# A change to a kernel

A Trainium2 kernel in raw Bass. Each change is traced through the code before it is run; then its result is given, and at the end why.

## The inputs

From the reference program:

~~~python
D_MODEL = 1024
BATCH = 1
SEQ = 256
DEPTH = 1
MEM_LEN = 256
MEM_HEADS = 4
MEM_HEAD_DIM = D_MODEL // MEM_HEADS
A_HEADS = 8
A_HEAD_DIM = 64
A_WIDTH = A_HEADS * A_HEAD_DIM
MOBA_BLOCK = 256
MOBA_TOPK = 3
B_HEADS = 4
B_QK_DIM = 64
B_V_DIM = 2 * B_QK_DIM
B_QK_WIDTH = B_HEADS * 2 * B_QK_DIM
B_WIDTH = B_HEADS * B_V_DIM
MIX_WIDTH = A_WIDTH + B_WIDTH
IN_WIDTH = 3 * A_WIDTH + 2 * B_QK_WIDTH + B_WIDTH
IN_SPLITS = [A_WIDTH, 2 * A_WIDTH, 3 * A_WIDTH, 3 * A_WIDTH + B_QK_WIDTH, 3 * A_WIDTH + 2 * B_QK_WIDTH]
N_ATT_HEADS = A_HEADS + B_HEADS
REL_BUCKETS = 32
REL_MAX_DIST = 128
D_FF = -(-8 * D_MODEL // (3 * 256)) * 256
Q_BLOCK = 128
EPS = 1e-6
NEG_INF = -1e30
DEPTH_2 = 2
N_A = DEPTH_2 // 2
N_B = DEPTH_2 - N_A
N_MEM = 256
HEAD_DIM = 64
RWKV_HEADS = 12
RWKV_DIM = RWKV_HEADS * HEAD_DIM
MEM_DIM = MEM_HEADS * HEAD_DIM
MIX_WIDTH_2 = RWKV_DIM + MEM_DIM
DECAY_LORA = 64
AAA_LORA = 64
MV_LORA = 32
GATE_LORA = 128
A_IN = RWKV_IN + MEM_DIM
MLA_HEADS = 12
def setup_inputs(seed=0):
    out = dict(first_inputs(seed))
    for name, value in second_inputs(seed + 1).items():
        if name != "x":
            out[name + "_2"] = value
    return out
def setup_inputs(seed=0):
    import zlib
    import numpy as np
    out = dict(_drawn_inputs(seed))
    spreads = {}
    factors = {'moba_out_g': 3.377,
     'diff_subln_g': 3.821,
     'cross_norm_g': 8.0,
     'mem_norm_g': 8.0,
     'ffn_norm_g': 3.448,
     'mem_norm_g_2': 8.0,
     'a_norm1_g_2': 2.951,
     'a_aaa_bias_2': 3.092,
     'a_lnx_g_2': 6.161,
     'a_lnx_b_2': 4.619,
     'a_norm2_g_2': 3.496,
     'kv_norm_g_2': 8.0,
     'kv_latent_g_2': 8.0,
     'b_norm1_g_2': 8.0,
     'b_q_norm_g_2': 8.0,
     'b_norm2_g_2': 4.796,
     'final_norm_g_2': 2.857}
    for name, (base, spread) in spreads.items():
        noise = np.random.default_rng([zlib.crc32(name.encode()), seed]).standard_normal(out[name].shape)
        drawn = base * np.exp(spread * noise) if base else spread * noise
        out[name] = __import__('jax').numpy.asarray(drawn.astype(out[name].dtype))
    for name, factor in factors.items():
        out[name] = (out[name] * factor).astype(out[name].dtype)
    return out
~~~

## The kernel

This version passes the check below. Parts that the changes do not touch are left out, as marked.

~~~python
import math
import numpy as np
import concourse.bass as bass
from concourse import mybir
F32 = mybir.dt.float32
F32R = mybir.dt.float32r
I32 = mybir.dt.int32
ACT = mybir.ActivationFunctionType
ALU = mybir.AluOpType
AX = mybir.AxisListType
P = 128
S = 256
NT = S // P
D = 1024
KT = D // P
FF = 2816
NPAIR = FF // 256
KB = 1024
NEG = -1e30
HUGE = 3e38
EPS = 1e-6
LNX_EPS = 64e-5
RING = 4
UNIT = 2048
# ... lines 25 to 30 left out
LEVELS = 5
# ... lines 32 to 36 left out
class Signal:
    def __init__(self, nc, name, step=1, **stages):
        self.sem, self.step = nc.alloc_semaphore(name), step
        self.first, self.count, at = {}, stages, 0
        for stage, n in stages.items():
            self.first[stage] = at
            at += n
    def at(self, stage, n):
        assert 0 <= n < self.count[stage], (stage, n)
        return self.sem, self.step * (self.first[stage] + n + 1)
    def all(self, stage):
        return self.at(stage, self.count[stage] - 1)
# ... lines 49 to 51 left out
    def at(self, chain, n):
        return self.chains[chain].at("all", n)
    def all(self, chain):
        return self.chains[chain].all("all")
    def of(self, chain):
        return self.chains[chain].sem
class Steps:
    def __init__(self, nc, engine, name):
        self.engine, self.sem, self.n = engine, nc.alloc_semaphore(name), 0
    def mark(self, instruction):
        instruction.then_inc(self.sem, 1)
        self.n += 1
        return self.n
    def so_far(self):
        return self.sem, self.n
JOBS = {}
# ... lines 68 to 90 left out
JOBS["kvu0"] = ("kv_w_up_2", 2, 0, 1024, (0, 1, 2, 3))
JOBS["kvu1"] = ("kv_w_up_2", 2, 1024, 512, (0, 1))
for _g, _w in ((0, 512), (1, 512), (2, 128)):
    JOBS[f"bq{_g}"] = ("b_q_up_2", 4, 512 * _g, _w, (0, 1))
for _g in range(2):
# ... lines 96 to 102 stand in the diff
    units, of = [], {}
    for name, job in JOBS.items():
        of[name] = []
# ... lines 106 to 119 left out
        w, nk, c0, width, _ = job
# ... lines 121 to 128 left out
GAINS = {n: (i, name, w) for i, (n, name, w) in enumerate((
    ("lambda", "diff_lambda", 256), ("moba", "moba_out_g", 512), ("sub", "diff_subln_g", P), ("lat", "kv_latent_g_2", 256),
    ("q", "b_q_norm_g_2", 512)))}
# ... lines 132 to 138 stand in the diff
    return channels.rearrange("p k (u t) -> p k u t", t=P)
def backwards(channels):
    return by_tile(channels)[:, :, :, ::-1]
LATENT_TURNS = [("k", 0, 2), ("k", 1, 7), ("k", 2, 2), ("k", 3, 4), ("k", 4, 2), ("k", 5, 5), ("q", 0, 4), ("q", 1, 2), ("q", 2, 5),
# ... lines 143 to 148 left out
class Kernel:
    def __init__(self, nc, t, out_dram, total_units):
        self.nc, self.t, self.out_dram = nc, t, out_dram
        self.units, self.of = schedule()
# ... lines 153 to 155 left out
    def signals(self):
# ... lines 157 to 161 left out
        self.loaded = [nc.alloc_semaphore(f"weights_loaded_{s}") for s in range(RING)]
        self.first_loaded = nc.alloc_semaphore("first_half_loaded")
        self.first_hi = nc.alloc_semaphore("first_half_hi")
        self.first_lo = nc.alloc_semaphore("first_half_lo")
        self.hi_done = nc.alloc_semaphore("weights_hi")
        self.lo_done = nc.alloc_semaphore("weights_lo")
        self.used = nc.alloc_semaphore("weights_used")
        self.io_x = nc.alloc_semaphore("x_loaded")
        self.io_mem = [nc.alloc_semaphore(f"mem_loaded_{n}") for n in range(2)]
        self.io_vectors = nc.alloc_semaphore("vectors_loaded")
        self.io_mix = nc.alloc_semaphore("first_gain_loaded")
        self.io_gain_rows = nc.alloc_semaphore("gain_rows_loaded")
        self.io_table = nc.alloc_semaphore("bias_table_loaded")
        self.io_lines = nc.alloc_semaphore("bias_lines_written")
        self.io_bias = {tag: nc.alloc_semaphore(f"bias_loaded_{tag}") for tag in ("a", "b")}
        self.io_const = nc.alloc_semaphore("constants_loaded")
        self.io_lora = nc.alloc_semaphore("lora_loaded")
        self.io_out = nc.alloc_semaphore("output_stored")
        self.io_gain = [nc.alloc_semaphore(f"gain_loaded_{b}") for b in range(2)]
        self.dve = Steps(nc, nc.vector, "dve_steps")
# ... lines 182 to 206 stand in the diff
        self.ch_hi = Signal(nc, "channels_hi", **turns)
        self.ch_lo = Signal(nc, "channels_lo", **turns)
        self.x_gained = Signal(nc, "channels_gained", mix=4, mem=4, mem2=4)
        self.x_kept = Signal(nc, "residual_kept", mix=4)
        rows = [n for n, j in JOBS.items() if len(j) == 5 and n not in RESIDUAL and n not in BY_CHANNELS and n[:3] != "ain"]
        self.tok0 = Signal(nc, "first_token_tile", **{n: 1 for n in rows})
# ... lines 213 to 220 stand in the diff
        self.raw_made = Signal(nc, "raw_channels", ain=11)
        each = {f"ff{n}": NPAIR for n in range(3)}
        self.gate_made = Signal(nc, "gates_made", **each)
        self.gate_scaled = Signal(nc, "gates_scaled", **each)
        self.up_scaled = Signal(nc, "values_scaled", **each)
        self.silu = Signal(nc, "silu", **each)
        self.hidden = Signal(nc, "hidden", **each)
        self.hid_hi = Signal(nc, "hidden_hi", **each)
        self.hid_lo = Signal(nc, "hidden_lo", **each)
# ... lines 230 to 247 left out
    def rw_signals(self):
# ... lines 249 to 259 left out
        both = 2 * LEVELS
# ... lines 261 to 289 left out
    def sb(self, name, shape, dtype=F32):
        return self.nc.alloc_sbuf_tensor(name, shape, dtype)
    def work(self, name, kb, shape, dtype=F32):
        size = 4 * int(np.prod(shape[1:]))
        assert kb * KB + size <= self.arena_size, (name, kb * KB + size, self.arena_size)
        return self.nc.alloc_sbuf_tensor_at(name, shape, dtype, offset=int(self.arena + kb * KB))
    def memory(self):
# ... lines 297 to 302 left out
        self.x, self.xn = self.sb("x", [P, KT, S]), self.sb("xn", [P, NT, D])
        at = nc.sbuf_base + (-nc.sbuf_base) % 64
# ... lines 305 to 311 left out
        self.gcols, self.gn1 = self.sb("gain_columns", [P, KT * len(CHANNEL_GAINS)]), self.sb("gain_columns_n1", [P, KT])
        self.R = self.sb("inverse_rms_rows", [P, 2, S])
        self.ones, self.mean_col = self.sb("ones", [P, P]), self.sb("mean_column", [P, 2])
        self.ch_ms, self.ch_rstd = self.sb("channel_mean_squares", [P, 8, 4]), self.sb("channel_inverse_rms", [P, 8, 4])
        self.ident, self.minus_half = self.sb("ident", [P, P]), self.sb("minus_half", [P, 16])
# ... lines 317 to 322 stand in the diff
        self.same_head, self.centring = self.sb("same_head", [P, P]), self.sb("centring", [P, P])
        self.lnx_eps, self.unit = self.sb("lnx_eps", [P, 1]), self.sb("unit", [P, C])
        self.omk, self.omm = self.sb("one_less_k_a", [P, RWB]), self.sb("one_less_mu", [P, SHB])
        self.middle = self.sb("middle_of_decays", [P, 2])
# ... lines 327 to 331 left out
        work = self.work
# ... lines 333 to 336 left out
        self.bank = [nc.alloc_psum_tensor(f"bank{b}", [P, 512], F32)[:, :] for b in range(8)]
# ... lines 338 to 352 left out
        self.OC = {n: (work(f"{n}_channels_hi", kb, [P, KT, S], F32R), work(f"{n}_channels_lo", kb + 8, [P, KT, S], F32R))
                   for n, kb in (("mixed", 64), ("bmix", 33))}
# ... lines 355 to 361 stand in the diff
        self.cross_kT = work("cross_kT", 8, [P, KT, S])
# ... lines 363 to 365 left out
        self.mk_rows = [work(f"mem_k_rows_{n}", 64 + 2 * n, [P, NT, S]) for n in range(2)]
# ... lines 367 to 373 stand in the diff
        self.sh, self.qmT = work("shifted", 48, [P, SHB, S]), work("memory_queries", 94, [P, 2, S])
        self.kk, self.lr = work("removal_key", 68, [P, RWB, S]), work("learning_rate", 74, [P, RWB, S])
# ... lines 376 to 405 left out
    def job_rows(self, name, tok):
        _, _, c0, width, _ = JOBS[name]
# ... lines 408 to 425 left out
    def turned_blocks(self, stage, n):
        m = TURNS[stage][n][2]
        blocks = self.bank[self.turn_bank(stage, n)][:, 0:m * P].rearrange("p (k t) -> p k t", k=m)
        return blocks[:, :, ::-1] if stage == "mixed" and n < 2 else blocks
    def gain_cols(self, name, b=None):
        c0 = CHANNEL_GAINS[name][0]
        return self.gcols[:, c0:c0 + KT] if b is None else self.gcols[:, c0 + b:c0 + b + 1]
# ... lines 433 to 438 left out
    def rstd_cols(self, stage):
        if stage in ROW_NORMS:
            return self.row_rstd[:, ROW_NORMS.index(stage), :]
        return self.ch_rstd[:, CH_NORMS.index(stage), 0:2]
# ... lines 443 to 454 left out
    def in_turn(self, tag, i):
        n, step, _ = ATTENTIONS[tag]
# ... lines 457 to 481 left out
        at, w = {"a": (0, 64), "b": (512, P), "c": (0, 256), "l": (0, 64)}.get(tag, (RW, 64))
# ... lines 483 to 485 left out
    def exps(self, tag, j):
        n, step, _, _, total, _ = self.attention(tag)
# ... lines 488 to 499 left out
    def latent_heads(self, n):
        which, pair, _ = LATENT_TURNS[n]
        return (self.k96 if which == "k" else self.q96)[:, 2 * pair:2 * pair + 2, :]
    def scale_of(self, tag):
        return {"c": 0.0625, "l": float(QK) ** -0.5}.get(tag, 0.125)
    def col(self, name, b):
# ... lines 506 to 512 stand in the diff
    COL_OF[_n] = ROWS_LOADED
# ... lines 514 to 542 left out
def tensor_program(k):
    nc, PE, bank, ident = k.nc, k.nc.tensor, k.bank, k.ident[:, :]
    def matmul(out, lhs, rhs, start, stop):
        return nc.tensor.matmul(out, lhs, rhs, start=start, stop=stop)
    def warm(n, b):
        for _ in range(n):
            nc.tensor.transpose(bank[b][:, 0:P], ident, ident)
    def turns(stage, groups, *after):
        for sem, value in after:
# ... lines 552 to 561 left out
        if (stage, n, low) not in known:
# ... lines 563 to 565 left out
        if (stage, part, kk, low) not in known:
            known.add((stage, part, kk, low))
            PE.wait_ge(*(k.x_lo if low else k.x_hi).at(stage, KT * part + kk))
    PASSES = ((0, k.w_hi), (0, k.w_lo), (1, k.w_hi))
    def product(name, i, x, turned=None, split=None):
        u, k0, n = k.of[name][i]
        _, _, _, _, _, width, pitch = k.units[u]
        banks, first, final = JOBS[name][4], i == 0, i == len(k.of[name]) - 1
        s, segs = u % RING, [(c, min(512, width - c)) for c in range(0, width, 512)]
        PE.wait_ge(k.hi_done, u + 1)
        for tok in range(NT):
# ... lines 577 to 591 left out
    def first_pass(n, kks, p_, x, start=False, final=False):
        low, w = PASSES[p_]
# ... lines 594 to 616 left out
        first_pass(1, range(4), 1, x, final=True).then_inc(k.used, 1)
# ... lines 618 to 620 left out
    def channel_block(out, u, cols, k0, n, pitch, x, start, stop, turned=None, split=None):
        s = u % RING
        for p_, (low, w) in enumerate(PASSES):
# ... lines 624 to 634 left out
        _, _, _, _, _, width, pitch = k.units[u]
        first, final, tiles = i == 0, i == len(k.of[name]) - 1, width // P
# ... lines 637 to 649 left out
    def mean_squares(stage):
        PE.wait_ge(*k.sums.all(stage))
        for j in range(2 if stage == "n1" else 1):
            for tok in range(NT):
                c = 2 * j + tok
                m = matmul(bank[7][:, c:c + 1], k.R[:, j, tok * P:(tok + 1) * P], k.mean_col[:, 0:1], True, True)
        m.then_inc(k.ms.sem, 1)
# ... lines 657 to 670 left out
    def heads_turned(stage, blocks, banks=(4, 5, 6, 7), freed=()):
# ... lines 672 to 807 left out
        for tok in range(NT):
# ... lines 809 to 852 left out
    def feed_forward(n):
        name, stage = f"ff{n}", f"ffn{n}"
        def gates_and_values(pair, i):
            u, k0, nk = k.of[name][2 * pair + i]
            par = pair % 2
            PE.wait_ge(k.lo_done, u + 1)
            for j in range(2):
                for c in range(2):
                    m = channel_block(bank[2 * par + j][:, c * S:(c + 1) * S], u, 256 * j + P * c, k0, nk, 512, X,
                                      i == 0 and c == 0, i == c == 1, split=(stage, 0))
                if i == 1 and j == 0:
                    m.then_inc(k.gate_made.sem, 1)
# ... lines 865 to 872 stand in the diff
                for p_ in (0, 2, 1):
                    low, w = PASSES[p_]
                    if p_:
                        PE.wait_ge(*(k.hid_lo.at(name, pair) if low else (k.lo_done, u + 1)))
# ... lines 877 to 880 left out
                m.then_inc(k.used, 1)
                return
            PE.wait_ge(k.lo_done, u + 1)
            PE.wait_ge(*k.hid_hi.at(name, pair))
            for m_ in range(KT):
                for p_, (low, w) in enumerate(PASSES):
                    if m_ == 0 and low:
                        PE.wait_ge(*k.hid_lo.at(name, pair))
# ... lines 889 to 895 left out
        for pair in range(NPAIR):
# ... lines 897 to 912 left out
    def way_part(name, i, tiles, kks, start, final=False, ready=None):
        u, k0, _ = k.of[name][i]
# ... lines 915 to 954 left out
        which, pair, b = LATENT_TURNS[n]
        for sem, value in freed:
            PE.wait_ge(sem, value)
        rows = k.kcat if which == "k" else k.qr
        for j, (h, tok) in enumerate((h, tok) for h in (2 * pair, 2 * pair + 1) for tok in range(NT)):
# ... lines 960 to 986 left out
    def way_out(kk, blocks, first=False, final=False):
        i, at = divmod(kk, 4)
# ... lines 989 to 1012 left out
    def latent_attention():
        _, _, spans, off, total, _ = k.attention("l")
# ... lines 1015 to 1047 left out
        way_out(3, range(4)).then_inc(k.used, 1)
        latent_pair(5)
        way_out(4, range(4))
        way_out(5, range(4), final=True).then_inc(k.used, 1)
    latent_attention()
# ... lines 1053 to 1082 stand in the diff
    def decays_and_rates(m_):
        for b in range(2 * m_, 2 * m_ + 2) if m_ < 3 else ():
            if b == 0:
                PE.wait_ge(k.io_lora, 64)
                PE.wait_ge(*k.r_kept.all("n1"))
                PE.wait_ge(*k.shifted.at("sh", SHIFTED.index(18)))
# ... lines 1089 to 1288 left out
def vector_program(k):
    nc, V, bank = k.nc, k.nc.vector, k.bank
# ... lines 1291 to 1299 left out
        s, cols = u % RING, slice(n * UNIT // 4, (n + 1) * UNIT // 4)
        assert split["n"] == u
        V.wait_ge(k.hi_done, u + 1)
        low = V.tensor_tensor(k.w_lo[:, s, cols], k.w_raw[:, s, cols], k.w_hi[:, s, cols].bitcast(F32), ALU.subtract)
# ... lines 1304 to 1310 left out
        for tok in range(NT):
# ... lines 1312 to 1316 left out
        hi, low = k.turn_target(stage)
# ... lines 1318 to 1323 left out
        tok, k0, m = TURNS[stage][n]
# ... lines 1325 to 1328 left out
    def gained_lo(stage, n, rows):
        hi, low = k.turn_target(stage)
        tok, k0, m = TURNS[stage][n]
        cols = (slice(None), slice(k0, k0 + m), slice(tok * P, (tok + 1) * P))
# ... lines 1333 to 1345 left out
    def rows_of(name):
        _, _, _, width, banks = JOBS[name]
# ... lines 1348 to 1351 left out
        for c in range(0, width, 512):
            w = min(512, width - c)
            rows, made = k.job_rows(name, 0)[:, c:c + w], bank[banks[c // 512]][:, 0:w]
# ... lines 1355 to 1358 left out
    def heads_kept(name):
        for n in range(2) if name[:2] == "in" else (1,):
            V.wait_ge(*((k.used, k.of[name][-1][0] + 1) if n else k.blocks.at(name, 0)))
            made = k.product_bank(name, n).rearrange("p (k t) -> p k t", k=2)
            if name[:2] == "in":
                V.wait_ge(*k.r_kept.all("mix"))
                heads, R = k.job_heads(name, n), k.R[:, 0:1, :].to_broadcast((P, 2, S))
                if int(name[2]) % 3 == 0:
                    heads, made, R = backwards(heads), by_tile(made), by_tile(R)
                V.tensor_tensor(heads, made, R, ALU.mult).then_inc(k.kept_v.sem, 1)
            else:
                V.tensor_copy(k.job_heads(name, n), made).then_inc(k.kept_v.sem, 1)
# ... lines 1371 to 1373 left out
    def split_lo(stage, part, b):
        hi, low = k.split_target(stage, part)
        V.wait_ge(*k.x_hi.at(stage, KT * part + b))
        V.scalar_tensor_tensor(out=low[:, b, :], in0=k.x[:, b, :], scalar=k.split_gain(stage, part, b), in1=hi[:, b, :].bitcast(F32),
                               op0=ALU.mult, op1=ALU.subtract).then_inc(k.x_lo.sem, 1)
    def add(name, made, n, b, ending):
        V.wait_ge(*((k.used, ending + 1) if n == made - 1 else k.blocks.at(name, n)))
        V.tensor_tensor(k.x[:, b:b + 2, :], k.product_bank(name, n).rearrange("p (k t) -> p k t", k=2), k.x[:, b:b + 2, :],
                        ALU.add).then_inc(k.added.sem, 1)
    def residual(name, b0=0):
        stage = RESIDUAL[name]
# ... lines 1385 to 1400 stand in the diff
        residual(name, b0)
    def sum_blocks(stage, j=0):
        sq = k.sq[stage + "_2" * j]
        V.wait_ge(*k.ch_squares.at(stage, 9 if j else 1))
        k.dve.mark(V.tensor_tensor(sq[:, 0:4, :], sq[:, 0:4, :], sq[:, 4:8, :], ALU.add))
        V.wait_ge(*k.dve.so_far())
        k.dve.mark(V.tensor_tensor(sq[:, 0:2, :], sq[:, 0:2, :], sq[:, 2:4, :], ALU.add))
        V.wait_ge(*k.dve.so_far())
        V.tensor_tensor(k.R[:, j, :], sq[:, 0, :], sq[:, 1, :], ALU.add).then_inc(k.sums.sem, 1)
# ... lines 1410 to 1416 stand in the diff
    def attention(tag, between=None, finish=None):
# ... lines 1418 to 1421 left out
        def inverse(i):
# ... lines 1423 to 1432 left out
            V.wait_ge(*k.dve.so_far())
# ... lines 1434 to 1445 left out
        def maxima(heads):
            for h in heads:
                V.wait_ge(*k.qk.at(tag, h))
                b, scale = bank[4 + h % 2], k.scale_of(tag)
                if h >= 4 and step == 1:
                    V.wait_ge(*k.o.at(tag, h - 4))
                if bias:
# ... lines 1453 to 1458 left out
                    for tok in range(NT):
                        cols = slice(off[tok], off[tok] + spans[tok])
                        r = V.tensor_tensor_reduce(out=k.lbuf[:, h % 2, cols], in0=b[:, cols], in1=k.head_bias(tag, h)[:, cols],
                                                   scale=-scale, scalar=HUGE, op0=ALU.add, op1=ALU.min,
                                                   accum_out=stat(h)[:, tok:tok + 1])
# ... lines 1464 to 1530 left out
    V.tensor_reduce(out=k.lamb[:, 0:2], in_=k.lprod[:, :, :], axis=AX.X, op=ALU.add).then_inc(k.dve_once.sem, 1)
# ... lines 1532 to 1549 left out
            V.tensor_tensor(k.gn1[:, :], k.gain_cols("n1"), k.gain_cols("final"), ALU.mult).then_inc(k.dve_once.sem, 1)
# ... lines 1551 to 1572 left out
        for tok in range(NT):
# ... lines 1574 to 1592 left out
        for tok in range(NT):
            V.wait_ge(*k.rows_a.at(name, tok))
            V.tensor_scalar(k.mem_v[n][:, tok, :], bank[tok][:, 256:512], k.rstd_cols("mem2")[:, tok:tok + 1], None,
                            ALU.mult).then_inc(k.rows_v.sem, 1)
# ... lines 1597 to 1600 left out
        for tok in range(NT):
# ... lines 1602 to 1605 left out
        V.tensor_tensor(stat[:, 0:2], stat[:, 0:2], k.rstd_cols("cross"), ALU.mult).then_inc(k.maxed.sem, 1)
    def cross_exps_normed(h):
# ... lines 1608 to 1611 left out
        for tok in range(NT):
            cols = slice(tok * S, (tok + 1) * S)
# ... lines 1614 to 1618 left out
        high, low = k.OC["oc"]
# ... lines 1620 to 1640 left out
    def feed_forward(n):
        name, stage = f"ff{n}", f"ffn{n}"
        R = k.R[:, 0:1, :].to_broadcast((P, 2, S))
        def pairs(b):
            return bank[b][:, :].rearrange("p (k t) -> p k t", k=2)
        for pair in range(NPAIR):
# ... lines 1647 to 1654 left out
            else:
                V.wait_ge(*k.hid_lo.at(name, pair - 1))
            V.tensor_tensor(k.gates[:, par, :, :], pairs(2 * par), R, ALU.mult).then_inc(k.gate_scaled.sem, 1)
            V.wait_ge(k.used, u + 2)
            V.tensor_tensor(k.values[:, par, :, :], pairs(2 * par + 1), R, ALU.mult).then_inc(k.up_scaled.sem, 1)
# ... lines 1660 to 1662 left out
            V.wait_ge(*k.up_scaled.at(name, pair))
            V.tensor_tensor(k.values[:, par, :, :], k.gates[:, par, :, :], k.values[:, par, :, :], ALU.mult).then_inc(k.hidden.sem, 1)
            V.wait_ge(*k.hid_hi.at(name, pair))
# ... lines 1666 to 1672 stand in the diff
    product("ain0", 0)
    mean_squares("n1")
# ... lines 1675 to 1677 left out
    V.wait_ge(*k.r_kept.all("n1"))
    recurrence_vector(k, attention, product, low_part, split)
    for b in range(KT):
        V.scalar_tensor_tensor(out=k.x[:, b, :], in0=k.x[:, b, :], scalar=k.gain_cols("final", b), in1=k.R[:, 0, :], op0=ALU.mult,
                               op1=ALU.mult).then_inc(k.x1.sem, 1)
# ... lines 1683 to 1685 left out
    V.wait_ge(*k.dve.so_far())
# ... lines 1687 to 1689 left out
    V.wait_ge(*k.dve.so_far())
# ... lines 1691 to 1696 left out
        k.dve.mark(V.scalar_tensor_tensor(out=red, in0=around, scalar=-part, in1=src, op0=ALU.mult, op1=ALU.add))
# ... lines 1698 to 1726 left out
    def rotate(src, heads, stage, part=0):
        for tok in range(NT):
# ... lines 1729 to 1740 left out
    last = ["kvu1", "bq0", "bq1", "bq2"]
# ... lines 1742 to 1764 left out
    def latent_attention():
        _, _, spans, off, total, _ = k.attention("l")
        high, low = k.OC["bmix"]
        def stat(j):
            return k.stats[:, j % 4, :]
        for i in range(MLA_HEADS + 4):
            if i < MLA_HEADS:
# ... lines 1772 to 1776 left out
                for tok in range(NT):
                    cols = slice(off[tok], off[tok] + spans[tok])
                    r = V.tensor_tensor_reduce(out=k.lbuf[:, i % 2, cols], in0=bank[4 + i % 2][:, cols], in1=k.causal[:, cols],
                                               scale=-k.scale_of("l"), scalar=HUGE, op0=ALU.add, op1=ALU.min,
                                               accum_out=stat(i)[:, tok:tok + 1])
# ... lines 1782 to 1784 left out
            if 1 <= i <= MLA_HEADS:
# ... lines 1786 to 1790 left out
                for tok in range(NT):
                    cols = slice(off[tok], off[tok] + spans[tok])
# ... lines 1793 to 1802 left out
            if 6 <= i < 14:
                low_part(k.of["bout1"][(i - 6) // 4][0], (i - 6) % 4)
    latent_attention()
    residual_job("bout0", 0)
# ... lines 1807 to 1818 stand in the diff
    name = f"ain{g}"
    return (k.used, k.of[name][-1][0] + 1) if g == 4 or n == 1 else k.blocks.at(name, 0)
def recurrence_vector(k, attention, product, low_part, split):
    nc, V, bank, sh = k.nc, k.nc.vector, k.bank, k.sh
    rB, kB = sh[:, 0:RWB, :], sh[:, RWB:2 * RWB, :]
    kk, lr, cs, ar = k.kk, k.lr, k.cs, k.ar
    R = k.R[:, 1:2, :].to_broadcast((P, 2, S))
    def raw_pair(g, n):
        made = bank[JOBS[f"ain{g}"][4][n]][:, :].rearrange("p (k t) -> p k t", k=2)
        b = AIN_PAIRS[g][n][0]
        V.wait_ge(*made_by(k, g, n))
        if b >= SHB:
            V.tensor_tensor(k.qmT[:, :, :], made, R, ALU.mult).then_inc(k.raw_made.sem, 1)
            return
        at = SHIFTED.index(b)
        if at >= 4:
            V.wait_ge(*k.shifted.at("sh", at - 3))
        V.tensor_tensor(k.raw[at // 2 % 2], made, R, ALU.mult).then_inc(k.raw_made.sem, 1)
# ... lines 1837 to 1862 left out
        V.tensor_tensor_scan(out=cs[:, b, :, :].rearrange("p c t -> p (c t)"), data0=k.reset[:, :, :].rearrange("p c t -> p (c t)"),
                             data1=k.sig[:, b, :, :].rearrange("p c t -> p (c t)"), initial=0.0, op0=ALU.mult,
                             op1=ALU.add).then_inc(k.dve_once.sem, 1)
# ... lines 1866 to 1876 left out
        V.scalar_tensor_tensor(out=kk[:, b, :], in0=kB[:, b, :], scalar=k.col("a_k_k_2", b),
                               in1=bank[4 + b // 2][:, b % 2 * S:(b % 2 + 1) * S], op0=ALU.mult, op1=ALU.mult).then_inc(k.dve_once.sem, 1)
# ... lines 1879 to 1904 left out
        k.dve.mark(V.scalar_tensor_tensor(out=removals(half), in0=of_chunks(kk, half), scalar=-1.0, in1=decays(k.down, half, 0),
                                          op0=ALU.mult, op1=ALU.mult))
# ... lines 1907 to 1956 left out
    for half in range(2):
# ... lines 1958 to 2031 left out
    V, made = k.nc.vector, k.bank[5][made_side(n, 1), 0:RWB * C].rearrange("p (b v) -> p b v", b=RWB)
# ... lines 2033 to 2040 left out
def scalar_program(k):
    nc, A, bank = k.nc, k.nc.scalar, k.bank
# ... lines 2043 to 2053 left out
        s, cols = u % RING, slice(n * UNIT // 4, (n + 1) * UNIT // 4)
# ... lines 2055 to 2110 left out
    def residual(name, b0=0):
        stage = RESIDUAL[name]
        for b in range(b0, KT if len(JOBS[name]) == 2 else b0 + 4):
            A.wait_ge(*k.added.at(stage, b // 2))
            split_hi(stage, 0, b)
            if b % 4 == 3 and (name, b) != ("ff1", 7):
                A.activation(k.sq[stage][:, b - 3:b + 1, :], k.x[:, b - 3:b + 1, :], ACT.Square).then_inc(k.ch_squares.sem, 1)
# ... lines 2118 to 2399 left out
    def latent_attention():
        _, _, spans, off, total, _ = k.attention("l")
        for i in range(MLA_HEADS + 3):
            if i < MLA_HEADS:
# ... lines 2404 to 2406 left out
                for tok in range(NT):
                    cols = slice(off[tok], off[tok] + spans[tok])
                    e = A.activation(k.exps("l", i)[:, cols], k.lbuf[:, i % 2, cols], ACT.Exp, bias=k.stats[:, i % 4, tok:tok + 1],
                                     scale=-1.0, accum_out=k.stats[:, i % 4, 2 + tok:3 + tok])
# ... lines 2411 to 2415 left out
            if 2 <= i < MLA_HEADS + 2:
# ... lines 2417 to 2421 left out
                A.activation(k.ptbuf[:, at:at + total], bank[6 + j % 2][:, 0:total], ACT.Copy).then_inc(k.pt.sem, 1)
            if (i >= 4 and i % 2 == 0) or i == MLA_HEADS + 2:
                n = i // 2 - 2
                A.wait_ge(*k.pair_made.at("l", n))
                A.activation(k.OC["bmix"][0][:, n, :], bank[2 + n % 2][:, 0:S], ACT.Copy).then_inc(k.pair_hi.sem, 1)
            if 2 <= i < 10:
                high_part(k.of["bout1"][(i - 2) // 4][0], (i - 2) % 4)
    latent_attention()
# ... lines 2430 to 2445 stand in the diff
        A.wait_ge(*k.raw_made.at("ain", raw_of(g, n)))
        for b in AIN_PAIRS[g][n]:
            at = SHIFTED.index(b)
            A.activation(sh[:, b, :], k.raw[at // 2 % 2][:, at % 2, :], ACT.Copy, scale=k.omm[:, b:b + 1]).then_inc(k.kept.sem, 1)
    A.wait_ge(*k.pool_once.all("less"))
    keep_pair(0, 0)
    A.wait_ge(*k.shifted.at("sh", SHIFTED.index(18)))
    A.activation(sh[0:64, 18, :], sh[0:64, 18, :], ACT.Tanh).then_inc(k.act_once.sem, 1)
    A.wait_ge(*k.shifted.at("sh", SHIFTED.index(19)))
# ... lines 2455 to 2559 left out
def gpsimd_program(k):
# ... lines 2561 to 2580 left out
    def channel_norm(stage):
        ms, rstd = k.ch_ms[:, CH_NORMS.index(stage), :], k.ch_rstd[:, CH_NORMS.index(stage), :]
        G.wait_ge(*k.ms_kept.all(stage))
        if stage == "cross":
            k.pool.mark(G.tensor_scalar(rstd[:, 0:2], ms[:, 0:2], EPS, k.scale_of("c") ** -2, ALU.add, ALU.mult))
        else:
            k.pool.mark(G.tensor_scalar(rstd[:, 0:2], ms[:, 0:2], EPS, None, ALU.add))
        G.wait_ge(*k.pool.so_far())
        G.tensor_tensor(rstd[:, 0:2], rstd[:, 0:2], k.minus_half[:, 0:2], ALU.pow).then_inc(k.rstd_done.sem, 1)
        if stage in ("ffn0", "ffn1", "ffn2"):
            G.wait_ge(*k.rstd_done.all(stage))
            diagonals(stage, 0, rstd[:, 0:2])
# ... lines 2593 to 2671 left out
    G.wait_ge(*k.pool.so_far())
# ... lines 2673 to 2679 left out
    for c0, w, base in ((0, P, 0), (P, S, P)):
        G.wait_ge(*k.pool.so_far())
# ... lines 2682 to 2688 left out
    G.wait_ge(*k.dve_once.all("k_turned"))
    for tok in range(NT):
# ... lines 2691 to 2697 stand in the diff
    nc.sync.dma_start(k.w_raw[:, 0, 0:1024], k.t["weights"][0][:, 0:1024]).then_inc(k.first_loaded, 16)
    nc.sync.dma_start(k.w_raw[:, 0, 1024:UNIT], k.t["weights"][0][:, 1024:UNIT]).then_inc(k.loaded[0], 16)
    for u in range(1, k.total_units):
# ... lines 2701 to 2710 stand in the diff
    k = Kernel(nc, t, out_dram, total_units)
    tensor_program(k)
# ... lines 2713 to 2742 left out
def constants():
    half = 16
# ... lines 2745 to 2749 left out
def place_unit(unit, spec, arrays):
    if spec[0] == "pair":
        _, names, pair, k0 = spec
# ... lines 2753 to 2760 left out
    _, name, k0, nk, c0, width, pitch = spec
# ... lines 2762 to 2792 left out
~~~

## The check

Each version is built for the chip and then run in the instruction-level simulator with its race detector on. The run must end, and the outputs must be finite and agree with the reference within bounds. A version can fail by a data race, a semaphore race, a deadlock, NaN or inf, wrong values, a read of memory that it has not written, or a refusal by the build. The simulator fills memory that was never written with NaN and refuses most reads of bytes that still belong to an earlier tile.

## Change 1, to the kernel above

~~~diff
--- before.py
+++ after.py
@@ -96,7 +96,7 @@
     JOBS[f"bout{_g}"] = ("b_w_out_2", KT, 512 * _g, 512, (2 * _g, 2 * _g + 1))
 JOBS["ff2"] = (("b_ffn_gu_2",), "b_ffn_down_2")
 RESIDUAL = {"out0": "cross", "out1": "cross", "co0": "ffn0", "co1": "ffn0", "aout0": "ffn1", "aout1": "ffn1",
-            "bout0": "ffn2", "bout1": "ffn2", "ff0": "n1", "ff1": "kvb", "ff2": "last"}
+            "bout0": "ffn2", "bout1": "ffn2", "ff0": "n1", "ff1": "kvb"}
 BY_CHANNELS = ("in0", "in1", "in3", "in4", "ck0", "ck1", "cq0", "cq1")
 SOURCE = {"out": "mixed", "co": "oc", "aout": "amix", "bout": "bmix"}
 def schedule():
@@ -132,7 +132,7 @@
 CHANNEL_GAINS = {n: (KT * i, name) for i, (n, name) in enumerate((
     ("mix", "mix_norm_g"), ("cross", "cross_norm_g"), ("ffn0", "ffn_norm_g"), ("final", "final_norm_g"), ("n1", "a_norm1_g_2"),
     ("ffn1", "a_norm2_g_2"), ("kv", "kv_norm_g_2"), ("b1", "b_norm1_g_2"), ("ffn2", "b_norm2_g_2"),
-    ("last", "final_norm_g_2"), ("mem", "mem_norm_g"), ("mem2", "mem_norm_g_2")))}
+    ("mem", "mem_norm_g"), ("mem2", "mem_norm_g_2")))}
 ATTENTIONS = {"a": (8, 1, True), "b": (4, 2, True), "c": (4, 1, False), "m0": (4, 1, False), "m1": (4, 1, False),
               "l": (12, 1, True)}
 def by_tile(channels):
@@ -182,25 +182,27 @@
         self.act = Steps(nc, nc.scalar, "act_steps")
         self.pool = Steps(nc, nc.gpsimd, "pool_steps")
         norms = dict(mix=2, mem=2, moba=2, sub=8, mem2=2, cross=1, ffn0=1, n1=1, ffn1=1, kvb=1, lat=2, qlat=2, ffn2=1,
-                     last=1)
+                     last=2)
         self.squares = Signal(nc, "squares_summed", mix=2, mem=2, moba=2, sub=8, mem2=2, lat=2, qlat=2)
         self.rstd_done = Signal(nc, "inverse_rms", **norms)
         self.normed = Signal(nc, "rows_normed", moba=2, sub=8, lat=2, qlat=2)
         stages = list(SPLITS)
-        self.added = Signal(nc, "residual_added", **{n: KT // 2 for n in stages + ["last"]})
+        self.added = Signal(nc, "residual_added", **{n: KT // 2 for n in stages})
         self.x_hi = Signal(nc, "residual_hi", **{n: KT * m for n, m in SPLITS.items()})
         self.x_lo = Signal(nc, "residual_lo", **{n: KT * m for n, m in SPLITS.items()})
-        self.ch_squares = Signal(nc, "residual_squares", cross=2, ffn0=2, n1=10, ffn1=2, kvb=2, ffn2=2, last=4)
-        self.sums = Signal(nc, "squares_of_blocks_summed", cross=1, ffn0=1, n1=2, ffn1=1, kvb=1, ffn2=1, last=1)
-        self.ms = Signal(nc, "mean_squares", **{n: 1 for n in stages + ["last"]})
-        self.ms_kept = Signal(nc, "mean_squares_kept", **{n: 1 for n in stages + ["last"]})
+        self.ch_squares = Signal(nc, "residual_squares", cross=2, ffn0=2, n1=10, ffn1=2, kvb=2, ffn2=2)
+        self.sums = Signal(nc, "squares_of_blocks_summed", cross=1, ffn0=1, n1=2, ffn1=1, kvb=1, ffn2=1)
+        self.ms = Signal(nc, "mean_squares", **{n: 1 for n in stages})
+        self.ms_kept = Signal(nc, "mean_squares_kept", **{n: 1 for n in stages})
         wide = dict(mix=1, ffn0=1, n1=2, ffn1=1, ffn2=1)
         self.diag = Signal(nc, "inverse_rms_diagonal", **wide)
         self.r_made = Signal(nc, "inverse_rms_broadcast", mix=1, ffn0=1, n1=1, ffn1=1, ffn2=1)
         self.r_kept = Signal(nc, "inverse_rms_broadcast_kept", mix=1, ffn0=1, n1=1, ffn1=1, ffn2=1)
         self.x1 = Signal(nc, "second_residual", n1=KT)
-        self.last_gained = Signal(nc, "output_gained", last=KT)
-        self.last_turned = Signal(nc, "output_turned", last=2)
+        self.io_last = nc.alloc_semaphore("output_gain_loaded")
+        self.last_made = Signal(nc, "output_rows_made", last=4)
+        self.last_squares = Signal(nc, "output_squares_summed", last=4)
+        self.last_gained = Signal(nc, "output_rows_gained", last=4)
         self.last_rows_v = Signal(nc, "output_rows_by_dve", last=2)
         self.last_rows_a = Signal(nc, "output_rows_by_act", last=2)
         self.turned = Signal(nc, "blocks_turned", **turns)
@@ -213,8 +215,8 @@
         plain = {n: (2 if JOBS[n][3] > 512 or n[:4] == "kv_m" else 1) for n in rows}
         self.rows_v = Signal(nc, "rows_by_dve", **plain)
         self.rows_a = Signal(nc, "rows_by_act", **plain)
-        self.blocks = Signal(nc, "channel_blocks_made", **{n: (3 if n[:2] == "ff" else 0 if n == "ain4" else 1)
-                                                           for n in JOBS if n in RESIDUAL or n in BY_CHANNELS or n[:3] == "ain"})
+        self.blocks = Signal(nc, "channel_blocks_made", **{n: (0 if n in ("ff2", "ain4") else 3 if n[:2] == "ff" else 1)
+                                                           for n in JOBS if n in RESIDUAL or n == "ff2" or n in BY_CHANNELS or n[:3] == "ain"})
         self.kept_v = Signal(nc, "heads_kept_by_dve", **{n: 2 if n[:2] == "in" else 1 for n in BY_CHANNELS})
         self.kept_a = Signal(nc, "heads_kept_by_act", **{n: 1 for n in BY_CHANNELS if n[:2] != "in"})
         self.mem_normed = Signal(nc, "memory_rows_normed", mem=2)
@@ -317,6 +319,7 @@
         self.cols = self.sb("cols", [P, 64])
         self.row_rstd = self.sb("row_inverse_rms", [P, 8, 2])
         self.rstd2 = self.sb("rstd2", [P, 16])
+        self.last_ms = self.sb("output_mean_squares", [P, 4])
         self.stats, self.lamb = self.sb("stats", [P, 4, 8]), self.sb("lambda_", [P, 8])
         self.masks = self.sb("chunk_masks", [P, 8, C], mybir.dt.bfloat16)
         self.head_of = self.sb("head_of", [P, RWB, RW_HEADS])
@@ -355,7 +358,7 @@
         self.OC["oc"] = (work("oc_channels_hi", 40, [P, KT, S], F32R), work("oc_channels_lo", 72, [P, KT, S], F32R))
         self.OC["amix"] = (work("amix_channels_hi", 36, [P, KT, S], F32R), work("amix_channels_lo", 60, [P, KT, S], F32R))
         self.sq = {n: work(f"squares_{n}", kb, [P, KT, S]) for n, kb in (
-            ("cross", 0), ("ffn0", 24), ("n1", 8), ("n1_2", 16), ("ffn1", 8), ("kvb", 24), ("ffn2", 24), ("last", 24))}
+            ("cross", 0), ("ffn0", 24), ("n1", 8), ("n1_2", 16), ("ffn1", 8), ("kvb", 24), ("ffn2", 24))}
         self.mem1_squares = work("mem1_squares", 24, [P, NT, D])
         self.cross_v, self.mem_squares = work("cross_v", 16, [P, NT, D]), work("mem_squares", 0, [P, NT, D])
         self.mem2, self.mem2_squares = work("mem2_rows", 56, [P, NT, D]), work("mem2_squares", 44, [P, NT, D])
@@ -367,7 +370,7 @@
         self.HH = work("hidden_hi", 46, [P, 2, 2, S], F32R)
         self.HL = work("hidden_lo", 50, [P, 2, 2, S], F32R)
         self.gates, self.values = work("gates", 54, [P, 2, 2, S]), work("values", 58, [P, 2, 2, S])
-        self.xg = work("output_gained", 8, [P, KT, S])
+        self.last_gain, self.last_sq = work("output_gain", 8, [P, D]), work("output_squares", 24, [P, 512])
         self.decay_up, self.aaa_up = work("decay_up", 80, [64, RW]), work("aaa_up", 80, [P, RW])
         self.gate_up, self.head_of_t = work("gate_up", 83, [P, RW]), work("head_of_t", 87, [RW_HEADS, RW])
         self.raw = [g[:, 0:2 * S].rearrange("p (k t) -> p k t", k=2) for g in self.gains]
@@ -506,7 +509,7 @@
         return self.cols[:, COL_OF[name] + b:COL_OF[name] + b + 1]
 Y_BANK, VARIANCE_BANK = (7, 7, 7, 6), (7, 7, 2, 3)
 ROW_NORMS = ("mix", "mem", "moba", "mem2", "lat", "qlat")
-CH_NORMS = ("cross", "ffn0", "n1", "ffn1", "kvb", "ffn2", "last")
+CH_NORMS = ("cross", "ffn0", "n1", "ffn1", "kvb", "ffn2")
 COL_OF, ROWS_LOADED = {}, 0
 for _n, _w in (("a_shift_mu_2", SHB * P), ("a_decay_bias_2", RW), ("a_aaa_bias_2", RW), ("a_k_k_2", RW), ("a_k_a_2", RW),
                ("a_r_k_2", RW), ("a_lnx_g_2", RW), ("a_lnx_b_2", RW)):
@@ -865,8 +868,33 @@
                     if pair == 0:
                         mean_squares(stage)
             m.then_inc(k.used, 1)
+        def rows_back(pair):
+            u, _, nk = k.of[name + "d"][pair]
+            if pair == 0:
+                for tok in range(NT):
+                    for b in range(KT):
+                        matmul(bank[4 + 2 * tok + b // 4][:, b % 4 * P:(b % 4 + 1) * P], k.x[:, b, tok * P:(tok + 1) * P], ident,
+                               b % 4 == 0, False)
+            PE.wait_ge(k.lo_done, u + 1)
+            PE.wait_ge(*k.hid_hi.at(name, pair))
+            for tok in range(NT):
+                for half in range(2):
+                    for p_, (low, w) in enumerate(PASSES):
+                        if low and tok == half == 0:
+                            PE.wait_ge(*k.hid_lo.at(name, pair))
+                        for kk in range(nk):
+                            m = matmul(bank[4 + 2 * tok + half][:, :], (k.HH, k.HL)[low][:, pair % 2, kk, tok * P:(tok + 1) * P],
+                                       w[:, u % RING, kk * D + 512 * half:kk * D + 512 * half + 512], False,
+                                       pair == NPAIR - 1 and p_ == 2 and kk == nk - 1)
+                    if pair == NPAIR - 1:
+                        m.then_inc(k.last_made.sem, 1)
+            if pair < NPAIR - 1:
+                m.then_inc(k.used, 1)
         def way_back(pair):
             u, _, nk = k.of[name + "d"][pair]
+            if n == 2:
+                rows_back(pair)
+                return
             if pair == 0:
                 PE.wait_ge(k.hi_done, u + 1)
                 PE.wait_ge(*k.hid_hi.at(name, pair))
@@ -1053,30 +1081,6 @@
     PE.wait_ge(*k.maxed.all("l"))
     channel_job("bout1", k.OC["bmix"])
     feed_forward(2)
-    PE.wait_ge(*k.up_scaled.all("ff2"))
-    PE.wait_ge(*k.added.at("last", 0))
-    def turned_back(blocks):
-        for b in blocks:
-            PE.wait_ge(*k.last_gained.at("last", b))
-            for tok in range(NT):
-                m = nc.tensor.transpose(bank[2 * tok + b // 4][:, b % 4 * P:(b % 4 + 1) * P], k.xg[:, b, tok * P:(tok + 1) * P], ident)
-            if b % 4 == 3:
-                m.then_inc(k.last_turned.sem, 1)
-    def squares_of(b, first, final):
-        for tok in range(NT):
-            m = matmul(bank[4][:, tok:tok + 1], k.sq["last"][:, b, tok * P:(tok + 1) * P], k.mean_col[:, 0:1], first and tok == 0,
-                       final and tok == 1)
-        return m
-    PE.wait_ge(*k.sums.all("last"))
-    squares_of(0, True, False)
-    squares_of(1, False, False)
-    PE.wait_ge(*k.ch_squares.at("last", 2))
-    squares_of(4, False, False)
-    squares_of(5, False, False)
-    PE.wait_ge(*k.ch_squares.at("last", 3))
-    squares_of(6, False, False)
-    squares_of(7, False, True).then_inc(k.ms.sem, 1)
-    turned_back(range(KT))
 def recurrence_tensor(k, matmul, heads_turned, attention, way_part, projection):
     nc, PE, bank, ident = k.nc, k.nc.tensor, k.bank, k.ident[:, :]
     sh, ar, bk = k.sh, k.ar, k.bk
@@ -1385,16 +1389,11 @@
         made, ending = (4, k.of[name + "d"][-1][0]) if len(JOBS[name]) == 2 else (2, k.of[name][-1][0])
         for n in range(made):
             add(name, made, n, b0 + 2 * n, ending)
-            if stage == "last" and n == 2:
-                V.wait_ge(*k.ch_squares.at("last", 1))
-                V.tensor_tensor(k.sq["last"][:, 0:2, :], k.sq["last"][:, 0:2, :], k.sq["last"][:, 2:4, :],
-                                ALU.add).then_inc(k.sums.sem, 1)
-            if n and stage != "last":
+            if n:
                 split_lo(stage, 0, b0 + 2 * n - 2)
                 split_lo(stage, 0, b0 + 2 * n - 1)
-        if stage != "last":
-            split_lo(stage, 0, b0 + 2 * made - 2)
-            split_lo(stage, 0, b0 + 2 * made - 1)
+        split_lo(stage, 0, b0 + 2 * made - 2)
+        split_lo(stage, 0, b0 + 2 * made - 1)
     def residual_job(name, b0):
         for i in range(len(k.of[name])):
             product(name, i)
@@ -1410,7 +1409,7 @@
     def mean_squares(stage):
         n = 4 if stage == "n1" else 2
         V.wait_ge(*k.ms.all(stage))
-        V.tensor_copy(k.ch_ms[:, CH_NORMS.index(stage), 0:n], bank[4 if stage == "last" else 7][:, 0:n]).then_inc(k.ms_kept.sem, 1)
+        V.tensor_copy(k.ch_ms[:, CH_NORMS.index(stage), 0:n], bank[7][:, 0:n]).then_inc(k.ms_kept.sem, 1)
     def heads_copied(stage, n, dst, rows=P):
         V.wait_ge(*k.ht_turned.at(stage, n))
         V.tensor_copy(dst, bank[k.heads_bank(stage, n)][0:rows, :].rearrange("p (k t) -> p k t", k=2)).then_inc(k.ht_v.sem, 1)
@@ -1666,7 +1665,8 @@
             V.tensor_tensor(k.HL[:, par, :, :], k.values[:, par, :, :], k.HH[:, par, :, :].bitcast(F32),
                             ALU.subtract).then_inc(k.hid_lo.sem, 1)
         lo(k.of[name + "d"][-1][0] + AHEAD)
-        residual(name)
+        if name in RESIDUAL:
+            residual(name)
     feed_forward(0)
     sum_blocks("n1")
     sum_blocks("n1", 1)
@@ -1807,12 +1807,23 @@
     residual_job("bout1", 4)
     sum_blocks("ffn2")
     feed_forward(2)
-    mean_squares("last")
-    V.wait_ge(*k.rstd_done.all("last"))
-    for half in range(2):
-        V.wait_ge(*k.last_turned.at("last", half))
-        V.tensor_scalar(k.xn[:, 0, 512 * half:512 * half + 512], bank[half][:, :], k.rstd_cols("last")[:, 0:1], None,
-                        ALU.mult).then_inc(k.last_rows_v.sem, 1)
+    def output_gained(n):
+        tok, cols = n // 2, slice(n % 2 * 512, n % 2 * 512 + 512)
+        V.wait_ge(*k.last_squares.at("last", n))
+        if n == 0:
+            V.wait_ge(k.io_last, 16)
+        V.tensor_tensor(k.xn[:, tok, cols], bank[4 + n][:, :], k.last_gain[:, cols], ALU.mult).then_inc(k.last_gained.sem, 1)
+    def output_rows(tok):
+        rows = k.xn[:, tok, 0:512]
+        V.wait_ge(*k.last_gained.at("last", 2 * tok))
+        V.wait_ge(*k.rstd_done.at("last", tok))
+        V.tensor_scalar(rows, rows, k.last_ms[:, 2 * tok + 1:2 * tok + 2], None, ALU.mult).then_inc(k.last_rows_v.sem, 1)
+    output_gained(0)
+    output_gained(1)
+    output_gained(2)
+    output_rows(0)
+    output_gained(3)
+    output_rows(1)
 def raw_of(g, n):
     return sum(len(pairs) for pairs in AIN_PAIRS[:g]) + n
 def made_by(k, g, n):
@@ -2430,16 +2441,23 @@
     residual_job("bout0", 0)
     residual_job("bout1", 4)
     feed_forward(2)
-    for b in range(KT):
-        A.wait_ge(*k.added.at("last", b // 2))
-        if b % 2 == 0:
-            A.activation(k.sq["last"][:, b:b + 2, :], k.x[:, b:b + 2, :], ACT.Square).then_inc(k.ch_squares.sem, 1)
-        A.activation(k.xg[:, b, :], k.x[:, b, :], ACT.Copy, scale=k.gain_cols("last", b)).then_inc(k.last_gained.sem, 1)
-    A.wait_ge(*k.rstd_done.all("last"))
-    for half in range(2):
-        A.wait_ge(*k.last_turned.at("last", half))
-        A.activation(k.xn[:, 1, 512 * half:512 * half + 512], bank[2 + half][:, :], ACT.Copy,
-                     scale=k.rstd_cols("last")[:, 1:2]).then_inc(k.last_rows_a.sem, 1)
+    def output_squares(n):
+        A.wait_ge(*k.last_made.at("last", n))
+        if n:
+            A.wait_ge(*k.last_squares.at("last", n - 1))
+        A.activation(k.last_sq[:, :], bank[4 + n][:, :], ACT.Square, scale=float(D) ** -0.5,
+                     accum_out=k.last_ms[:, n:n + 1]).then_inc(k.last_squares.sem, 1)
+    def output_rows(tok):
+        rows = k.xn[:, tok, 512:D]
+        A.wait_ge(*k.last_gained.at("last", 2 * tok + 1))
+        A.wait_ge(*k.rstd_done.at("last", tok))
+        A.activation(rows, rows, ACT.Copy, scale=k.last_ms[:, 2 * tok + 1:2 * tok + 2]).then_inc(k.last_rows_a.sem, 1)
+    output_squares(0)
+    output_squares(1)
+    output_squares(2)
+    output_rows(0)
+    output_squares(3)
+    output_rows(1)
 def recurrence_scalar(k, attention, product, hi, split):
     A, bank, sh = k.nc.scalar, k.bank, k.sh
     def keep_pair(g, n):
@@ -2691,7 +2709,13 @@
         G.tensor_copy(k.kcat[:, tok, :].rearrange("p (h d) -> p h d", d=QK)[:, :, 64:96],
                       k.ckr[:, tok, 256:288].unsqueeze(1).to_broadcast((P, MLA_HEADS, 32))).then_inc(k.pool_once.sem, 1)
     channel_norm("ffn2")
-    channel_norm("last")
+    nc.gpsimd.dma_start(k.last_gain[:, :], t["final_norm_g_2"].to_broadcast((P, D))).then_inc(k.io_last, 16)
+    for tok in range(NT):
+        first, both = (k.last_ms[:, 2 * tok + i:2 * tok + i + 1] for i in range(2))
+        G.wait_ge(*k.last_squares.at("last", 2 * tok + 1))
+        k.pool.mark(G.tensor_scalar(both, both, first, EPS, ALU.add, ALU.add))
+        G.wait_ge(*k.pool.so_far())
+        G.tensor_tensor(both, both, k.minus_half[:, 0:1], ALU.pow).then_inc(k.rstd_done.sem, 1)
 def sync_program(k):
     nc, SP = k.nc, k.nc.sync
     nc.sync.dma_start(k.xn[:, :, :], k.t["x"].rearrange("(t p) d -> p t d", p=P)).then_inc(k.io_x, 16)
@@ -2701,10 +2725,10 @@
         if u >= RING:
             SP.wait_ge(k.used, u - RING + 1)
         nc.sync.dma_start(k.w_raw[:, u % RING, :], k.t["weights"][u]).then_inc(k.loaded[u % RING], 16)
-    for half in range(2):
-        cols = slice(512 * half, 512 * half + 512)
-        for tok, rows in enumerate((k.last_rows_v, k.last_rows_a)):
-            SP.wait_ge(*rows.at("last", half))
+    for tok in range(NT):
+        for half, rows in enumerate((k.last_rows_v, k.last_rows_a)):
+            cols = slice(512 * half, 512 * half + 512)
+            SP.wait_ge(*rows.at("last", tok))
             nc.sync.dma_start(k.out_dram[tok * P:(tok + 1) * P, cols], k.xn[:, tok, cols]).then_inc(k.io_out, 16)
     SP.wait_ge(k.io_out, 64)
 def build(nc, t, out_dram, total_units):
~~~

### Trace

1. Hunks in order.
- `RESIDUAL`, `CHANNEL_GAINS`, `CH_NORMS`, `k.sq`: "ff2"/"last" dropped; `gcols` shrinks.
- Signals: `rstd_done` last=2; "last" leaves `added`, `ch_squares`, `sums`, `ms`, `ms_kept`; new `io_last`; `last_made`, `last_squares`, `last_gained` with 4 each; `blocks` ff2=0.
- Memory: `last_ms` [P,4]; `last_gain` at kb 8 (4 KiB), `last_sq` at kb 24 (2 KiB); `xg` gone.
- PE: `rows_back` into banks 4 to 7; old tail removed.
- DVE: `residual` skipped for ff2; `output_gained`, `output_rows`.
- ACT: `output_squares`, `output_rows`.
- Pool: DMA into `last_gain`, rstd per token tile.
- SP: stores by (tok, half).

2. Indices. `CHANNEL_GAINS` offsets come from `enumerate`, and `gcols` is sized by `len(CHANNEL_GAINS)`. "mem" moves from column 80 to 72, read through `gain_cols`. The loader of `gcols` and the value waited on for it are left out. `ch_ms` has 8 rows for 6 names. `rstd_done` "last" is the final stage, so earlier values stay.

3. Residual preload, pair 0. The output is `bank[4+2*tok+b//4][:, b%4*P:...]`: tok 0, b 0..3 fill bank 4, b 4..7 bank 5; tok 1 fills banks 6 and 7. lhsT is `k.x[:, b, tok*P:...]`, [128 channels, 128 tokens], and rhs is `ident`, so out[token, channel] = x. Both operands are F32 in SBUF, and the output is 128 fp32 columns in one bank. `start` is true at b = 0 and 4. The Trainium skill, "PSUM — Partial Sum Buffer", states that `first_mm` clears the written-bits of the whole bank and that later matmuls overwrite where the bit is clear. Blocks 1 to 3 therefore overwrite, and all 512 columns end with bits set.

4. Down product. lhsT is `HH`/`HL[:, pair%2, kk, tok tile]` and rhs is `w[:, u%RING, kk*D+512*half : +512]`. With `UNIT` 2048 and D 1024, nk is 2, and the last slice is 1536:2048, in bounds. Both operands are the F32R buffers, and N = 512 fills one bank. `start` is always False, so 11 pairs × 3 passes × 2 accumulate onto x. `PASSES` gives HH·hi, HH·lo, HL·hi. Waits: `lo_done` u+1 (DVE raises it after `V.wait_ge(k.hi_done, u + 1)`), `hid_hi.at`, and `hid_lo.at` before the first low pass. The unit layout in `place_unit` is left out; the pitch D is the only one that fits 2 × 1024.

5. Is `k.x` final when PE reads it? DVE `add` writes x. `gates_and_values(0, ·)` passes `split=(stage, 0)`, and the printed wait is `PE.wait_ge(*(k.x_lo if low else k.x_hi).at(stage, KT*part+kk))`. `split_lo` reads x after waiting on `x_hi`, which ACT raises after `A.wait_ge(*k.added.at(stage, b // 2))`. Also `mean_squares(stage)` waits `sums.all`. These precede `way_back(0)` if the pair loop issues pair 0's gates first, which `hid_hi` requires anyway. No later writer of x remains.

6. Are banks 4 to 7 free at the preload? It stands before any new wait. At pair 0, PE writes `bank[7][:, 0:2]` in `mean_squares("ffn2")`, and DVE copies it out with `V.tensor_copy(k.ch_ms..., bank[7][:, 0:n])`. The old pair-0 path waited `hid_hi.at(name, 0)` before touching these banks. That wait follows `hidden`, `gate_scaled`, R, rstd and `ms_kept`. The new preload drops ahead of it. The question is whether PE has already waited on something downstream of `ms_kept`. PE itself makes R (`r_made` ffn2=1) from `diagonals`, which Pool issues after `G.wait_ge(*k.ms_kept.all(stage))`. That broadcast must precede `PE.wait_ge(hid_hi.at(name, 0))` in PE order, or the passing version would deadlock. The broadcast is not inside the printed pair-0 head of `way_back`, so it precedes `way_back(0)`, and the DVE read of bank 7 is ordered.

7. The remaining question is the bank that receives the R broadcast and its reader, which raises `r_kept`. Banks 0 and 1 hold pair 0 (par 0) at that time, unscaled. Banks 2 and 3 take pair 1. If R goes into one of banks 4 to 7, the preload overwrites it unless PE has waited on `r_kept` or a successor. Pair 2's gates reuse banks 0 and 1 and need `gate_scaled`/`up_scaled` of pair 0, which would cover it, but only if issued before `way_back(0)`. If the order is gates 0, gates 1, `way_back(0)`, nothing printed covers it. The broadcast and the body of the pair loop (lines 897 to 912) are left out, so this stays open. Attention readers of banks 4 to 7 lie behind `bout`, which consumes their results.

8. Counts. `last_made` rises at the end of each (tok, half) of pair 10, n = 2·tok+half, on bank 4+n: values 1 to 4. `used` is not raised for the last unit, number U. SP waits at most `u - RING + 1`. `add` with `ending + 1` is skipped for ff2. `blocks` ff2=0 and `rows_back` raises nothing there. `lo(... + AHEAD)` is unchanged. The end of the pair loop is left out.

9. ACT against DVE on PSUM. ACT reads bank 4+n after `last_made.at(n)`, while PE has moved on to another bank. DVE reads bank 4+n after `last_squares.at(n)`, so the two never share a bank unordered. `last_sq` rewrites wait `last_squares.at(n-1)`. Square of (v/32) summed over 512 gives half of the mean square. `V.tensor_tensor` has one PSUM input, as allowed.

10. Pool arithmetic. tok 0 waits `last_squares` ≥ 2 and computes col1 = col1 + col0 + EPS; it waits on `pool.so_far()` and then applies pow −0.5. `rstd_done.at("last", 0)` follows. tok 1 waits ≥ 4 and uses columns 2 and 3. The scalars are one pointer and one immediate, all in SBUF. Deadlock test: ACT `output_rows(0)` needs `last_gained` 2 (DVE n=1, needs squares 2, done) and rstd 0 (done). DVE `output_gained(3)` needs squares 4, which ACT reaches after that. No cycle forms.

11. `xn`. DVE `output_rows(tok)` waits `last_gained.at(2*tok)` for columns 0:512. ACT waits `at(2*tok+1)` for 512:1024. SP waits `rows.at("last", tok)` per half; four DMAs give 64. The result is v·gain·rstd.

12. `last_gain` DMA. It is issued after `channel_norm("ffn2")`, whose wait `ms_kept.all("ffn2")` lies behind `sums`, the bout residual and latent attention. Earlier tenants of kb 8 to 12 are done by then, unless a feed-forward buffer sits there. The printed ones are at 46 to 62; the others are left out. `last_sq` overlays `sq["ffn2"]`, last read by `sum_blocks`, which `last_made` follows through PE's `sums.all` wait. DVE waits `io_last` 16 before the first read. `to_broadcast((P, D))` needs a [1, D] DRAM tensor, and the declaration is left out; the source may repeat in a DMA.

13. Weighing. No printed line gives a certain fault. The riskiest new access is the preload into banks 4 to 7 ahead of the `hid_hi` wait. Bank 7's mean-square read is closed by `G.wait_ge(*k.ms_kept.all(stage))` through the R broadcast. The R bank's reader rests on unseen lines, and a failure there would be a data race. The forecast on the printed lines is a pass.

Verdict before the run: it passes the check (chance of passing: 57 in 100).

### Result

The version passed the check. It also gave the right result on a Trainium2 chip.

## Why change 1 passed

A near version failed with a data race:

~~~text
PsumBankConflict: PSUM bank conflict (core 0): DVE READ(bank4) and the earlier Activation READ(bank4) both use PSUM bank 4, partitions 0-31, and nothing orders them: the earlier instruction is Activation instruction #653 and engine DVE is only synchronized with Activation instructions through #652.
Prior Instruction I-13012 : ACT Activation wait:S[output_rows_made]>=1 out=[dt.float32@output_squares_111_set:[[512, 128], [1, 512]], dt.float32@output_mean_squares_set:[[4, 128], [1, 1]]] in=[dt.float32@bank4_set:[[512, 128], [1, 512]], 0, 0.03125, 0] func=ActivationFunctionType.Square  update:S[output_squares_summed]++1
[cut]
~~~

From that version to this one:

~~~diff
--- before.py
+++ after.py
@@ -1810,5 +1810,5 @@
     def output_gained(n):
         tok, cols = n // 2, slice(n % 2 * 512, n % 2 * 512 + 512)
-        V.wait_ge(*k.last_made.at("last", n))
+        V.wait_ge(*k.last_squares.at("last", n))
         if n == 0:
             V.wait_ge(k.io_last, 16)
~~~

The change gives banks 4 to 7 two new readers on different engines: ACT's `ACT.Square` in `output_squares` and DVE's `V.tensor_tensor(k.xn[:, tok, cols], bank[4 + n][:, :], k.last_gain[:, cols], ALU.mult)` in `output_gained`. Both only read, yet the Trainium skill, "PSUM — Partial Sum Buffer", states that two engines on one bank and quadrant at once collide, reads against reads included, and that colliding readers mostly get wrong data.

The line that keeps it right is `V.wait_ge(*k.last_squares.at("last", n))`. ACT raises `last_squares` on the Square of bank 4+n itself, after `A.wait_ge(*k.last_made.at("last", n))`. One wait thus puts DVE behind both PE's last write and ACT's read of that bank, for n = 0 to 3.

The near version had `V.wait_ge(*k.last_made.at("last", n))` there. Both engines were released by the same PE increment, with nothing between them. The message names that pair: DVE READ(bank4) against Activation READ(bank4), the prior instruction I-13012 waiting on `output_rows_made>=1`, with `func=ActivationFunctionType.Square`, scale 0.03125 (1024^-0.5) and the update of `output_squares_summed`. That is `output_squares(0)`; the DVE read is `output_gained(0)`, the read of bank 4 whose wait the diff changes. Message and skill page agree. No chip run of the near version is shown.

The trace in hindsight. Step 9 decided it, tying DVE's read of bank 4+n to `last_squares.at(n)`. Step 13 ranked the preload as the riskiest access, while the near run broke at the ACT and DVE reads of step 9.

Steps 6 and 7 rested on the left-out R broadcast and pair loop; steps 2, 4, 8 and 12 on the left-out `gcols` loader, `place_unit`, loop end, tenants of kb 8 and DRAM declaration. The pass with the race detector on settles these for the simulator: the preload is ordered after earlier readers of banks 4 to 7, on lines that are not all printed. The chip run shows right values.

To carry over. When a change gives one PSUM bank and quadrant two readers on ScalarE and VectorE, check that one waits for the other's read, not merely that both wait on the matmul's semaphore; reads against reads collide too.
